# A change to a kernel

A Trainium2 kernel in raw Bass. Each change is traced through the code before it is run; then its result is given, and at the end why.

## The inputs

From the reference program:

~~~python
D_MODEL = 1024
BATCH = 1
SEQ = 2048
DEPTH = 1
DEC_BATCH = 8
DEC_SEQ = 8
PAST_LEN = 4096
PAGE_SIZE = 128
RET_HEADS = 4
RET_DK = 128
RET_DV = 128
RET_WIDTH = RET_HEADS * RET_DV
RET_CHUNK = 128
MLA_HEADS = 8
MLA_NOPE = 64
MLA_ROPE = 32
MLA_V = 64
MLA_WIDTH = MLA_HEADS * MLA_V
Q_LORA = 384
KV_LORA = 256
Q_BLOCK = 128
ROPE_BASE = 10000.0
EPS = 1e-6
N_IN = 2 * RET_HEADS * RET_DK + 2 * RET_WIDTH + Q_LORA + KV_LORA + MLA_ROPE + MLA_WIDTH + 2 * D_MODEL
kernel_name = 'retention_mla_gated_hybrid_step'
_drawn_inputs = setup_inputs
def setup_inputs(seed: int = 0) -> dict:
    key = jax.random.key(seed)
    ks = jax.random.split(key, 20)
    f32 = jnp.float32
    n_pages = PAST_LEN // PAGE_SIZE
    n_pool = (5 * DEC_BATCH * n_pages) // 4
    def nrm(k, shape, scale):
        return jax.random.normal(k, shape, f32) * scale
    x_prompt = nrm(ks[0], (BATCH, SEQ, D_MODEL), 1.0)
    x_sample = nrm(ks[1], (DEC_BATCH, DEC_SEQ, D_MODEL), 1.0)
    cache_kv_latent = nrm(ks[2], (DEPTH, n_pool, PAGE_SIZE, KV_LORA), 1.0)
    cache_k_rope = nrm(ks[3], (DEPTH, n_pool, PAGE_SIZE, MLA_ROPE), 1.0)
    state_retention = nrm(ks[4], (DEPTH, DEC_BATCH, RET_HEADS, RET_DK, RET_DV), 0.5)
    page_table = jax.random.permutation(ks[5], n_pool)[:DEC_BATCH * n_pages].reshape(DEC_BATCH, n_pages).astype(jnp.int32)
    norm_gain = 1.0 + nrm(ks[6], (DEPTH, D_MODEL), 0.02)
    w_in = nrm(ks[7], (DEPTH, D_MODEL, N_IN), D_MODEL ** -0.5)
    q_norm_gain = 1.0 + nrm(ks[8], (DEPTH, Q_LORA), 0.02)
    kv_norm_gain = 1.0 + nrm(ks[9], (DEPTH, KV_LORA), 0.02)
    w_uq = nrm(ks[10], (DEPTH, Q_LORA, MLA_HEADS * (MLA_NOPE + MLA_ROPE)), Q_LORA ** -0.5)
    w_uk = nrm(ks[11], (DEPTH, KV_LORA, MLA_HEADS, MLA_NOPE), KV_LORA ** -0.5)
    w_uv = nrm(ks[12], (DEPTH, KV_LORA, MLA_HEADS, MLA_V), KV_LORA ** -0.5)
    w_branch_ret = nrm(ks[13], (DEPTH, RET_WIDTH, D_MODEL), RET_WIDTH ** -0.5)
    w_branch_mla = nrm(ks[14], (DEPTH, MLA_WIDTH, D_MODEL), MLA_WIDTH ** -0.5)
    w_out = nrm(ks[15], (DEPTH, D_MODEL, D_MODEL), D_MODEL ** -0.5)
    final_norm_gain = 1.0 + nrm(ks[16], (D_MODEL,), 0.02)
    return {'x_prompt': x_prompt, 'x_sample': x_sample,
            'cache_kv_latent': cache_kv_latent, 'cache_k_rope': cache_k_rope,
            'state_retention': state_retention, 'page_table': page_table,
            'norm_gain': norm_gain, 'w_in': w_in, 'q_norm_gain': q_norm_gain,
            'kv_norm_gain': kv_norm_gain, 'w_uq': w_uq, 'w_uk': w_uk, 'w_uv': w_uv,
            'w_branch_ret': w_branch_ret, 'w_branch_mla': w_branch_mla, 'w_out': w_out,
            'final_norm_gain': final_norm_gain}
def setup_inputs(seed=0):
    import zlib
    import numpy as np
    out = dict(_drawn_inputs(seed))
    spreads = {}
    factors = {'cache_kv_latent': 7.208,
     'cache_k_rope': 8.0,
     'q_norm_gain': 8.0,
     'kv_norm_gain': 2.719,
     'final_norm_gain': 2.86}
    for name, (base, spread) in spreads.items():
        noise = np.random.default_rng([zlib.crc32(name.encode()), seed]).standard_normal(out[name].shape)
        drawn = base * np.exp(spread * noise) if base else spread * noise
        out[name] = __import__('jax').numpy.asarray(drawn.astype(out[name].dtype))
    for name, factor in factors.items():
        out[name] = (out[name] * factor).astype(out[name].dtype)
    return out
~~~

## The kernel

This version passes the check below. Parts that the changes do not touch are left out, as marked.

~~~python
import math
from contextlib import ExitStack
import numpy as np
import concourse.bass as bass
from concourse import mybir
F32 = mybir.dt.float32
F32R = mybir.dt.float32r
I32 = mybir.dt.int32
ALU = mybir.AluOpType
ACT = mybir.ActivationFunctionType
AX = mybir.AxisListType
ds = bass.ds
P = 128
D_MODEL, SEQ, DEC_B, DEC_T, PAST = 1024, 2048, 8, 8, 4096
PAGE = 128
RH, RD = 4, 128
NH, NOPE, ROPE, VD = 8, 64, 32, 64
QL, KL = 384, 256
QD = NOPE + ROPE
# ... lines 20 to 22 left out
NKT = D_MODEL // P
TILES = SEQ // P
# ... lines 25 to 28 left out
N_PAGES = PAST // PAGE
NEG = -1e30
def kit(nc, ctx):
# ... lines 32 to 38 left out
    def sb(name, shape, dt=F32):
        return ctx.enter_context(nc.sbuf_tensor(name, shape, dt))
    def ps(name, shape):
        return ctx.enter_context(nc.psum_tensor(name, shape, F32))
    def sem(name):
        taken.append(nc.alloc_semaphore(name))
        return taken[-1]
# ... lines 46 to 60 left out
    cp, sp = angles(ROPE)
# ... lines 62 to 84 left out
def front(nc, T):
    SEC = 4
    ST = SEQ // SEC
    PER = ST // P
# ... lines 89 to 92 left out
    NC = len(CTILES)
    QK_END, V_END, G_END = 2 * RH, NC - 24, NC - 20
    SLOTS = 2 * NC
    QC, KC = QL // P, KL // P
    CV, CQ, CK = 2 * RH, 3 * RH, 3 * RH + QC
    PE_TILE = 2 * RH + QC + KC
# ... lines 99 to 119 left out
    with ExitStack() as ctx:
        sb, ps, sem = kit(nc, ctx)
        def pair(name, shape):
            return sb(name + "_hi", shape, F32R), sb(name + "_lo", shape, F32R)
        ident, gain, ones = sb("a_ident", [P, P]), sb("a_gain", [P, NKT]), sb("a_ones", [P, 2])
# ... lines 125 to 168 left out
        st = sb("m_s", [P, RH, RD])
# ... lines 170 to 183 left out
        (first, consts, memset, halves, squared, squared_v, mean, rs, scaled, turned, h_his, h_los, w_his, w_los, z_mm, sig, z_v, z_a,
         p_in, p_hi, p_lo, pe_up) = (sem("a_" + x) for x in (
             "first consts memset halves squared squared_v mean rs scaled turned h_his h_los w_his w_los z_mm sig z_v z_a "
             "p_in p_hi p_lo pe_up").split())
        x_in, d_in = [sem(f"a_x_in{t}") for t in range(PER)], sem("a_d_in")
        w_in, z_st = [sem(f"a_w_in{u}") for u in range(2)], [sem(f"a_z_st{j}") for j in range(3)]
# ... lines 190 to 192 left out
        S = {x: sem("m_" + x) for x in names}
        zin_qk, zin_c, zin_g = (sem("m_zin_" + x) for x in "qk c g".split())
        st_ro, st_c, st_q, st_k, st_p, st_v, st_s, st_r = (sem("m_st_" + x) for x in "ro c q k p v s r".split())
        tabled, gathered = sem("d_tabled"), sem("d_gathered")
        lq_in, lq_nil, lq_hi, lq_lo, lq_q, lq_made, lq_oh, lq_ol, lq_st = (sem("l_" + x) for x in "in nil hi lo q made oh ol st".split())
        s_in, s_out = ([sem(f"d_{x}{u}") for u in range(2)] for x in ("s_in", "s_out"))
        s_high, s_low, s_cross, s_up, s_new, s_own, s_whole, vm_h, vm_l, sums, spread = (sem("d_" + x) for x in (
# ... lines 200 to 214 left out
        def stored(eng, i):
            if i >= 0:
                eng.wait_ge(z_st[i % 3], 16 * sum(2 if k < NC else 1 for k in range(i % 3, i + 1, 3)))
# ... lines 218 to 241 left out
        LAST = SLOTS * SEC + 2
# ... lines 243 to 254 left out
        def _(sp):
            def load_x(s):
                for t in range(PER):
                    if s:
                        sp.wait_ge(turned, NKT * s + 1)
                    sp.dma_start(xt[:, t], T["x_prompt"][(PER * s + t) * P:(PER * s + t + 1) * P, :]).then_inc(x_in[t], 16)
# ... lines 261 to 274 left out
            def gather(i):
# ... lines 276 to 279 left out
                rows = slice(k * PAGE, (k + 1) * PAGE)
                sp.dma_start(T["LAT"][b, rows], T["lat_pool"][ds(page, 1)].rearrange("a p c -> (a p) c")).then_inc(gathered, 16)
                sp.dma_start(T["PEK"][b, rows], T["pe_pool"][ds(page, 1)].rearrange("a p c -> (a p) c")).then_inc(gathered, 16)
# ... lines 283 to 288 left out
            def store_state(j):
                h, u = divmod(j, 2)
                sp.wait_ge(s_new, j + 1)
                sp.dma_start(T["st_s"][4 * u:4 * u + 4, h].rearrange("b d v -> d b v"), state[u]).then_inc(s_out[u], 16)
            def tile(e, k):
# ... lines 294 to 325 left out
                elif k == 5:
# ... lines 327 to 329 left out
                    if not sample:
                        done(sp, "ctl", e)
                        for x, src in ((1, pe_lo), (0, pe_hi)):
                            sp.dma_start(T["PE"][x, :, c], src[:].bitcast(F32)).then_inc(st_p, 16)
                elif k == 7:
                    done(sp, "qtl", e)
                    for x, src in enumerate((qd_hi[0:NOPE], qd_lo[0:NOPE]) if sample else (qt_hi[0:QD], qt_lo[0:QD])):
                        dst = T["QS"][x] if sample else T["QT"][:, x, :, c].rearrange("h d t -> d h t")
                        sp.dma_start(dst, src.bitcast(F32)).then_inc(st_q, 16)
                    if sample:
                        for x, src in enumerate((qd_hi, qd_lo)):
                            sp.dma_start(T["QR"][:, x], src[NOPE:QD].rearrange("r h t -> r (h t)").bitcast(F32)).then_inc(st_r, 16)
                elif k == 9 and not sample:
                    if prompt(e) % 2:
                        done(sp, "knl", e)
                        both = slice(c.start - P, c.stop)
                        for x, halves in enumerate((kn_hi, kn_lo)):
                            for y, src in enumerate(halves):
                                for o in range(2):
                                    dst = T["KT"].rearrange("(y a e) x d t -> y e x d a t", y=2, e=2)[y, o, x, :, :, both]
                                    sp.dma_start(dst, src[64 * o:64 * o + 64].bitcast(F32)).then_inc(st_k, 16)
                    done(sp, "vvl", e)
                    sp.dma_start(T["VS"][c], vs[:].bitcast(F32)).then_inc(st_v, 16)
                elif k == (30 if sample else 10):
                    done(sp, "rol", e)
                    for x, src in enumerate((ro_hi, ro_lo)):
                        sp.dma_start(T["ROT"][x, :, c].rearrange("(h p) t -> p h t", p=P), src[:, :, 0:w].bitcast(F32)).then_inc(st_ro, 16)
# ... lines 357 to 364 left out
            sp.dma_start(ident[:], T["ident"]).then_inc(first, 16)
# ... lines 366 to 371 left out
            for dst, src in ((decay[:], T["decay"][:, :, 0:P]), (keep[:], T["keep"]), (q_gain[:], T["q_norm_gain"]),
                             (kv_gain[:], T["kv_norm_gain"].to_broadcast([P, KL])), (gam[:], T["gam"]),
                             (decay_s[:], T["decay"][:, :, P:P + NS]), (keep_s[:], T["keep_dec"]), (row_of[:], T["row_of"])):
                sp.dma_start(dst, src).then_inc(consts, 16)
            for g in range(LAST):
# ... lines 377 to 386 left out
                    else:
                        sp.wait_ge(p_lo, k)
                    sp.dma_start(piece_raw(k), PIECES[k][2]).then_inc(p_in, 16)
                each_tile(g, tile)
                if 0 <= g - 8 < DEC_B * N_PAGES:
                    gather(g - 8)
                if g == LQ + 6:
                    done(sp, "rota", LQ_TILE - 1)
                    sp.dma_start(ukt_raw, T["w_ukt"]).then_inc(lq_in, 16)
                elif g == LQ + 14:
                    sp.wait_ge(lq_nil, 2)
                    sp.wait_ge(st_q, 32 * LQ_TILE)
                    for x in range(2):
# ... lines 400 to 412 stand in the diff
            sp.wait_ge(st_p, 32 * TILES)
            sp.wait_ge(st_q, 32 * (TILES + 1))
            sp.wait_ge(st_k, 64 * TILES)
            sp.wait_ge(st_v, 16 * TILES)
            sp.wait_ge(st_ro, 32 * (TILES + 1))
            for u in range(2):
                sp.wait_ge(s_out[u], 16 * RH)
            sp.wait_ge(st_s, 16)
            sp.wait_ge(st_r, 32)
            sp.wait_ge(lq_st, 16 * KC)
        def bc(ap, *shape):
            return ap.to_broadcast(list(shape))
        def over_heads(ap, heads):
# ... lines 426 to 431 left out
        def _(g_):
# ... lines 433 to 435 left out
            g_.memset(st[:], 0.0).then_inc(memset, 1)
            for x in (st_hi, st_lo):
                g_.memset(x[:].bitcast(F32), 0.0).then_inc(memset, 1)
            def power(s):
                g_.wait_ge(halves, 1)
                g_.wait_ge(mean, s + 1)
                if s == 0:
                    g_.tensor_tensor(rstd_x[0:NS, PER:PER + 1], ms[0:NS, PER:PER + 1], half[0:NS, 0:1], ALU.pow)
                else:
                    g_.wait_ge(scaled, PER * s + 1)
                g_.tensor_tensor(rstd_x[:, 0:PER], ms[:, 0:PER], half[:, 0:PER], ALU.pow).then_inc(rs, 1)
            def tile(e, k):
# ... lines 448 to 452 left out
                elif k == -4:
                    done(g_, "rota", e)
                    if e == 0:
                        g_.wait_ge(consts, 128)
                    g_.tensor_tensor(zqk, zqk, decay_s[:] if sample else decay[:], ALU.mult).then_inc(S["rotd"], 1)
                elif k == -2:
# ... lines 459 to 462 left out
                    g_.tensor_tensor(qk_lo[:, :, 0:w], zqk, qk_hi[:, :, 0:w].bitcast(F32), ALU.subtract).then_inc(S["qkl"], 1)
                elif k == -1:
                    done(g_, "cgh", e)
                    g_.tensor_tensor(cg_lo[:, :, 0:w], zcq, cg_hi[:, :, 0:w].bitcast(F32), ALU.subtract).then_inc(S["cgl"], 1)
# ... lines 467 to 474 left out
                elif k == (2 if sample else 3):
                    done(g_, "ah", e)
                    g_.tensor_tensor(a_lo[0:w, :, 0:w], am[0:w, :, 0:w], a_hi[0:w, :, 0:w].bitcast(F32), ALU.subtract).then_inc(S["al"], 1)
# ... lines 478 to 481 left out
                elif k == 7 and not sample:
                    done(g_, "sh", e)
                    g_.tensor_tensor(st_lo[:], st[:], st_hi[:].bitcast(F32), ALU.subtract).then_inc(S["sl"], 1)
                elif k == (29 if sample else 8):
                    done(g_, "roh", e)
                    g_.tensor_tensor(ro_lo[:, :, 0:w], zg[:, :, 0:w], ro_hi[:, :, 0:w].bitcast(F32), ALU.subtract).then_inc(S["rol"], 1)
# ... lines 488 to 490 left out
            def masked_values(j):
# ... lines 492 to 496 left out
                rows = bc(row_of[:, 4 * u:4 * u + 4].rearrange("p (a b) -> p a b", b=1), NS, 4, RD)
                for out, src, by in ((vm_hi, v_hi, vm_h), (vm_lo, v_lo, vm_l)):
                    g_.tensor_tensor(out, bc(src[0:NS, h:h + 1].bitcast(F32), NS, 4, RD), rows, ALU.mult).then_inc(by, 1)
# ... lines 500 to 510 left out
        def _(a):
            def square(s, n, t, x, rows, arrived):
                a.wait_ge(arrived, 16 * (s + 1))
                a.wait_ge(squared, 3 * min(s, 1) + 4 * max(s - 1, 0) + n)
                a.activation(junk_x[0:rows], x, ACT.Square, accum_out=ss[0:rows, t:t + 1]).then_inc(squared, 1)
# ... lines 516 to 558 left out
            def copy(out, src, name):
                a.activation(out, src, ACT.Copy).then_inc(S[name], 1)
# ... lines 561 to 564 left out
            def tile(e, k):
# ... lines 566 to 622 left out
                if k == 3 and not sample:
# ... lines 624 to 626 left out
                    if n:
                        a.wait_ge(st_p, 32 * n)
                    a.activation(pe_hi[:], bk[0:ROPE, B1, KL:KL + P], ACT.Copy)
                    copy(ct_hi[:, :, n % 2], bk[:, B1, 0:KL].rearrange("p (c t) -> p c t", c=KC), "cth")
                elif k == 5:
# ... lines 632 to 639 left out
                    for x in range(2):
                        out = qd_hi[0:NOPE] if sample else qt_hi[0:QD]
                        rows = slice(0, NOPE if sample else QD)
# ... lines 643 to 700 left out
            for g in range(LAST):
# ... lines 702 to 709 left out
                if k is not None:
                    a.wait_ge(p_in, 16 * (k + 1))
                    if k == 0:
                        a.wait_ge(consts, 128)
# ... lines 714 to 722 left out
                for c in range(KC):
                    if g == LQ + 22 + 2 * c:
                        a.wait_ge(lq_made, KC)
                        a.wait_ge(st_q, 32 * LQ_TILE)
                        a.activation(ql[c][:, :, 0:NS].rearrange("p b (h t) -> p h b t", h=NH),
                                     bk[:, B0 + c].rearrange("p (h b t) -> p h b t", h=NH, b=DEC_B), ACT.Copy).then_inc(lq_oh, 1)
# ... lines 729 to 732 left out
        def _(v):
# ... lines 734 to 756 left out
            def low_w(i):
                m = CTILES[i % NC][1]
                v.wait_ge(w_his, i + 1)
                low = w_hi[:, i % 2, :, m:2 * m] if i % NC == PE_TILE else w_lo[:, i % 2, :, 0:m]
# ... lines 761 to 780 left out
            def low(out, src, hi, name):
# ... lines 782 to 786 left out
            def tile(e, k):
# ... lines 788 to 862 left out
                    v.tensor_tensor(st[:], st[:], bc(gam[:].rearrange("p (a b) -> p a b", b=1), P, RH, RD), ALU.mult).then_inc(S["s2"], 1)
                elif k == 5:
                    done(v, "qth", e)
                    out, hi = (qd_lo[0:NOPE], qd_hi[0:NOPE]) if sample else (qt_lo[0:QD], qt_hi[0:QD])
                    rows = slice(0, NOPE if sample else QD)
# ... lines 868 to 895 left out
                if sample:
                    if k >= 6 and k % 2 == 0 and (k - 6) // 2 < UNITS:
                        j = (k - 6) // 2
                        v.wait_ge(s_high, j + 1)
                        v.tensor_tensor(ss_lo, state[j % 2], ss_hi.bitcast(F32), ALU.subtract).then_inc(s_low, 1)
# ... lines 901 to 936 left out
            for k in range(NKT):
                v.wait_ge(h_his, 2 * NKT)
                v.scalar_tensor_tensor(h_lo[:, k, ST:ST + NS], bk[:, 3, k * NS:(k + 1) * NS], gain[:, k:k + 1],
                                       h_hi[:, k, ST:ST + NS].bitcast(F32), ALU.mult, ALU.subtract).then_inc(h_los, 1)
            for g in range(LAST):
# ... lines 942 to 949 left out
                if k is not None:
                    v.wait_ge(p_hi, k + 1)
                    if k == 0:
                        v.wait_ge(consts, 128)
                    v.scalar_tensor_tensor(PIECES[k][1], piece_raw(k), q_gain[:, k:k + 1] if k < QC else 1.0, PIECES[k][0].bitcast(F32),
                                           ALU.mult, ALU.subtract).then_inc(p_lo, 1)
# ... lines 956 to 962 left out
                if g == LQ + 15:
                    v.wait_ge(lq_hi, 1)
                    v.tensor_tensor(ukt_lo, ukt_raw, ukt_hi.bitcast(F32), ALU.subtract).then_inc(lq_lo, 1)
                for c in range(KC):
                    if g == LQ + 23 + 2 * c:
                        v.wait_ge(lq_oh, c + 1)
                        v.tensor_tensor(ql[c][:, :, NS:2 * NS].rearrange("p b (h t) -> p h b t", h=NH),
                                        bk[:, B0 + c].rearrange("p (h b t) -> p h b t", h=NH, b=DEC_B),
                                        ql[c][:, :, 0:NS].rearrange("p b (h t) -> p h b t", h=NH).bitcast(F32),
                                        ALU.subtract).then_inc(lq_ol, 1)
# ... lines 973 to 976 left out
        def _(p):
            def turn(s, k):
# ... lines 979 to 984 left out
                else:
                    p.wait_ge(scaled, PER)
# ... lines 987 to 1031 left out
            def tile(e, k):
# ... lines 1033 to 1086 left out
                elif k == 3 and not sample:
# ... lines 1088 to 1090 left out
                    p.transpose(bk[0:ROPE, B1, KL:KL + P], ke[:], ident[:]).then_inc(S["ct"], 1)
                elif k == 4 and not sample:
# ... lines 1093 to 1096 left out
                    i.then_inc(S["st"], 1)
# ... lines 1098 to 1169 left out
            p.wait_ge(scaled, PER + 1)
# ... lines 1171 to 1174 left out
            for g in range(LAST):
                project(g)
                each_tile(g, tile)
                if g == LQ + 20:
# ... lines 1179 to 1182 left out
                    for c in range(KC):
                        for x in range(NH // 2):
                            w = slice(c * P, (c + 1) * P)
# ... lines 1186 to 1188 left out
def attend_paged(nc, T, ident, head, uv, ol):
    G, NG = 4, N_PAGES // 4
    W = G * PAGE
    NU = NG // 2 + 1
    with ExitStack() as ctx:
        sb, ps, sem = kit(nc, ctx)
        ones = sb("p_ones", [NS, P])
        hide = sb("p_hide", [NS, DEC_T])
        lat, pe = sb("p_lat", [P, 2, N_PAGES, KL]), sb("p_pe", [P, 2, N_PAGES, ROPE])
        lat_n, pe_n = sb("p_lat_n", [DEC_T, 2, KL]), sb("p_pe_n", [DEC_T, 2, ROPE])
        flip = sb("p_flip", [P, 2])
        qb = [sb(f"p_qb{u}", [P, 4, P], F32R) for u in range(2)]
        twice = [sb(f"p_twice{u}", [P, 2 * P]) for u in range(2)]
        lt = [[sb(f"p_lt{x}{u}", [P, 2, W], F32R) for x in range(2)] for u in range(2)]
        rt = [sb(f"p_rt{u}", [P, 2 * PAGE], F32R) for u in range(2)]
        low_q = sb("p_low_q", [NS, 2, W])
        sc = sb("p_sc", [P, 2, PAST // 2 + DEC_T])
        mx, nm = sb("p_mx", [P, 2, NU + 1]), sb("p_nm", [P, 2])
        prob = sb("p_prob", [P, 2, W])
        total, den, rinv, dg = sb("p_total", [P, 2, NU + 1]), sb("p_den", [NS, 1]), sb("p_rinv", [NS, 1]), sb("p_dg", [NS, NS])
        pt = [sb(f"p_pt{u}", [P, 2, G, P], F32R) for u in range(2)]
        nat = [[sb(f"p_nat{x}{u}", [P, G, KL], F32R) for x in range(2)] for u in range(3)]
        oc, rs = sb("p_oc", [P, KL]), sb("p_rs", [P, NS])
        fold, own = sb("p_fold", [P, NS]), sb("p_own", [P, 2, NH, DEC_T])
        uv_raw = lat[:, 0, 0:4].rearrange("p (c a) n -> p c (a n)", c=2)
        bk = ps("p_bank", [P, 8, 512])
        groups, units = "qk low sa two nl pv".split(), "ex tp pth ptl nhv".split()
        seqs = "nha mxn mxs nma nm tc den rcp dg of oc rs pr fh fin".split()
        thirds = "tq lth ltl".split()
        S = {x: sem("p_" + x) for x in groups + units + seqs + thirds}
# ... lines 1219 to 1225 stand in the diff
            if not (isinstance(b, int) and PER * b + j < -2):
                eng.wait_ge(S[name], PER * b + (j + 3))
        def third(eng, name, b, j, c):
            if PER * b + j >= 0:
                eng.wait_ge(S[name], 3 * PER * b + (3 * j + c + 3))
        def unit(eng, name, b, m):
            if NU * b + m >= 0:
                eng.wait_ge(S[name], NU * b + m + 3)
        def last_of(m):
            return 2 * m + 1 if m + 1 < NU else NG
        def opens(t):
            x = at(t)
            if x and (x[2] % 2 == 0):
                return x[0], x[1], x[2] // 2
        def seq(eng, name, b):
            if not (isinstance(b, int) and b < -2):
                eng.wait_ge(S[name], b + 3)
        LAG = PER + 2
        N = PER * DEC_B
        def at(t):
            b, j = divmod(t, PER)
            return (b, b % 2, j) if 0 <= t < N else None
        def ended(t):
            x = at(t)
            return x[0] if x and x[2] == NG else None
        def parity(u, j):
            return (PER * u + j) % 2
        def keys(j):
# ... lines 1254 to 1264 stand in the diff
                else:
                    sp.wait_ge(q_nil, b + 1)
                sp.dma_start(qb[u][:, 0:2].bitcast(F32), T["QL"][b]).then_inc(q_in[u], 16)
                for k in range(G):
                    sp.dma_start(qb[u][ROPE * k:ROPE * k + ROPE, 2 + k // 2].rearrange("r (x n) -> r x n", x=2).bitcast(F32), T["QR"][:, :, b * NS:(b + 1) * NS]).then_inc(q_in[u], 16)
            def load(b, u):
                for j in range(NG):
                    if j == 1:
# ... lines 1273 to 1281 stand in the diff
                sp.dma_start(pe_n[:, u], T["pe_s"][ds(b * DEC_T, DEC_T), :]).then_inc(zin[u][NG], 16)
            load(0, 0)
            load(1, 1)
            for r in range(1, DEC_B // 2):
                load(2 * r, 0)
                load(2 * r + 1, 1)
            for x in range(2):
                sp.dma_start(head[x][0:NOPE].bitcast(F32), T["KT"][0, x]).then_inc(head_in, 16)
                sp.dma_start(head[x][NOPE:QD].bitcast(F32), T["PE"][x]).then_inc(head_in, 16)
                sp.dma_start(head[2 + x][0:QD].bitcast(F32), T["QT"][0, x]).then_inc(head_in, 16)
            grp(sp, "nl", DEC_B - 2, NG)
            sp.dma_start(uv_raw, T["w_uv"].rearrange("(c p) n -> p c n", p=P)).then_inc(uv_in, 16)
            sp.wait_ge(head_in, 96)
        @block.gpsimd
        def _(g):
            for u in range(2):
                g.memset(qb[u][:, 2:4].bitcast(F32), 0.0).then_inc(q_nil, 1)
            g.memset(ones[:], 1.0).then_inc(ready, 1)
            def copy_keys(b, u, j):
                g.wait_ge(zin[u][j], 32 * (b // 2 + 1))
                third(g, "tq", b, j - 2, 0)
                two = twice[parity(u, j)]
                if j < NG:
                    src = pe[:, u, j * G:(j + 1) * G].rearrange("p k (x r) -> p k x r", x=1).to_broadcast([P, G, 2, ROPE])
                    g.tensor_copy(two[:].rearrange("p (k x r) -> p k x r", k=G, x=2), src).then_inc(S["two"], 1)
                else:
                    src = pe_n[:, u:u + 1].to_broadcast([DEC_T, 4, ROPE])
# ... lines 1309 to 1314 stand in the diff
                    g.wait_ge(S["nha"], NG // 2 * b + j // 2 + 3)
                else:
                    unit(g, "nhv", b, j // 2)
                g.tensor_tensor(nat[t % 3][1][0:rows, 0:n], src, nat[t % 3][0][0:rows, 0:n].bitcast(F32), ALU.subtract).then_inc(S["nl"], 1)
            copy_keys(0, 0, 0)
            copy_keys(0, 0, 1)
            for t in range(N + LAG):
                x = at(t + 2)
                if x:
                    copy_keys(*x)
                x = at(t - LAG + 1)
                if x:
                    values_low(*x)
        def side(u, m):
# ... lines 1329 to 1334 stand in the diff
                s = parity(u, j)
                rw = 2 * PAGE if j < NG else DEC_T
                grp(a, "qk", b, j - 2)
                third(a, "tq", b, j, 0)
                a.activation(rt[s][:, 0:rw], bk[:, 2, 0:rw], ACT.Copy, scale=flip[:, 0:1]).then_inc(S["lth"], 1)
                for c in range(2):
                    third(a, "tq", b, j, 1 + c)
                    a.activation(lt[s][0][:, c, 0:w], bk[:, c, 0:w], ACT.Copy).then_inc(S["lth"], 1)
            def exps(b, u, m):
                rows, w = (P, W) if m + 1 < NU else (NS, DEC_T)
                s = side(u, m)
                if b == 0 and m == 0:
                    a.wait_ge(ready, 3)
                if m == 0:
                    seq(a, "nm", b)
                    seq(a, "den", b - 2)
                unit(a, "tp", b, m - 2)
                a.activation(prob[0:rows, s, 0:w], sc[0:rows, u, m * W:m * W + w], ACT.Exp, bias=nm[0:rows, u:u + 1],
                             accum_out=total[0:rows, u, m:m + 1]).then_inc(S["ex"], 1)
            def probs_high(b, u, m):
                s = side(u, m)
                unit(a, "tp", b, m)
                bb, mm = divmod(NU * b + m - 2, NU)
                grp(a, "pv", bb, last_of(mm))
                if m + 1 < NU:
                    a.activation(pt[s][:, :, :, 0:NS].rearrange("p g k q -> p k g q"),
                                 bk[:, 5].rearrange("p (k g q) -> p k g q", k=G, g=2), ACT.Copy).then_inc(S["pth"], 1)
                else:
                    a.activation(pt[s][0:DEC_T, 0, 0, 0:NS], bk[0:DEC_T, 5, 0:NS], ACT.Copy).then_inc(S["pth"], 1)
            def values_high(b, u, j):
                third(a, "tq", b, j, 2)
                grp(a, "pv", b, j - 3)
                a.activation(nat[j % 3][0][:], lat[:, u, j * G:(j + 1) * G], ACT.Copy).then_inc(S["nha"], 1)
            def low_rows(b, u, j):
                w, n = keys(j)
                s = parity(u, j)
                grp(a, "qk", b, j)
                grp(a, "sa", b, j - 2)
                a.activation(low_q[:, s, 0:w], bk[64:128, 3 + s, 0:w], ACT.Copy).then_inc(S["low"], 1)
            keys_high(0, 0, 0)
            for t in range(N + LAG + 2):
# ... lines 1376 to 1382 stand in the diff
                    grp(a, "pv", b, NG)
                    seq(a, "of", b - 1)
                    a.activation(oc[:], bk[:, 6, 0:KL], ACT.Copy).then_inc(S["oc"], 1)
                if opens(t - LAG):
                    probs_high(*opens(t - LAG))
                if opens(t - LAG + 1):
                    exps(*opens(t - LAG + 1))
                x = at(t - LAG + 1)
                if x and x[2] % 2:
                    values_high(*x)
                if at(t):
                    low_rows(*at(t))
        @block.vector
        def _(v):
            v.wait_ge(consts, 48)
            for e in range(2):
                v.tensor_copy(fold[NS * e:NS * e + NS], ident[NS * e:NS * e + NS, NS * e:NS * e + NS]).then_inc(ready, 1)
            def keys_low(b, u, j):
                w, n = keys(j)
                s = parity(u, j)
                rw = 2 * PAGE if j < NG else DEC_T
                third(v, "lth", b, j, 0)
                v.scalar_tensor_tensor(rt[s][:, 0:rw], bk[:, 2, 0:rw], flip[:, 1:2], rt[s][:, 0:rw].bitcast(F32), ALU.mult,
                                       ALU.add).then_inc(S["ltl"], 1)
                for c in range(2):
                    third(v, "lth", b, j, 1 + c)
                    v.tensor_tensor(lt[s][1][:, c, 0:w], bk[:, c, 0:w], lt[s][0][:, c, 0:w].bitcast(F32), ALU.subtract).then_inc(S["ltl"], 1)
            def values_high(b, u, j):
                w, n = keys(j)
                rows = P if j < NG else DEC_T
                src = lat[:, u, j * G:(j + 1) * G] if j < NG else lat_n[:, u:u + 1]
# ... lines 1414 to 1419 stand in the diff
                if m + 1 < NU:
                    low, high = (pt[s][:, :, :, e * NS:e * NS + NS].rearrange("p g k q -> p k g q") for e in (1, 0))
                    v.tensor_tensor(low, bk[:, 5].rearrange("p (k g q) -> p k g q", k=G, g=2), high.bitcast(F32),
                                    ALU.subtract).then_inc(S["ptl"], 1)
                else:
                    v.tensor_tensor(pt[s][0:DEC_T, 0, 0, NS:2 * NS], bk[0:DEC_T, 5, 0:NS], pt[s][0:DEC_T, 0, 0, 0:NS].bitcast(F32),
                                    ALU.subtract).then_inc(S["ptl"], 1)
            def whole(b, u, j):
                w, n = keys(j)
                s = parity(u, j)
                grp(v, "low", b, j)
                m, e = divmod(j, 2)
                unit(v, "ex", b - 2, m)
                rows = slice(e * NS, e * NS + NS)
                dst = sc[rows, u, m * W:m * W + w]
                if j == 0:
                    seq(v, "nm", b - 2)
                if j < NG:
                    v.tensor_tensor_reduce(dst, bk[0:NS, 3 + s, 0:w], low_q[:, s, 0:w], 1.0, -3e38, ALU.add, ALU.max,
                                           mx[rows, u, m:m + 1]).then_inc(S["sa"], 1)
                else:
                    v.tensor_tensor(dst, bk[0:NS, 3 + s, 0:w], low_q[:, s, 0:w], ALU.add).then_inc(masked, 1)
                    grp(v, "sa", b, NG - 1)
                    v.tensor_reduce(mx[0:NS, u, NU:NU + 1], mx[NS:P, u, 0:NG // 2], AX.X, ALU.max).then_inc(S["mxn"], 1)
                    v.wait_ge(masked, b + 1)
                    v.tensor_tensor(dst, dst, hide[:], ALU.add).then_inc(S["sa"], 1)
                    grp(v, "sa", b, j)
                    v.tensor_reduce(mx[0:NS, u, m:m + 1], dst, AX.X, ALU.max).then_inc(S["mxs"], 1)
                    seq(v, "mxn", b)
                    seq(v, "mxs", b)
                    unit(v, "ex", b - 2, NU - 1)
                    v.tensor_reduce(nm[0:NS, u:u + 1], mx[0:NS, u], AX.X, ALU.max, negate=True).then_inc(S["nma"], 1)
                    v.tensor_reduce(nm[NS:P, u:u + 1], mx[0:NS, u], AX.X, ALU.max, negate=True).then_inc(S["nm"], 1)
            def inverse(b, u):
                unit(v, "ex", b, NU - 1)
                v.tensor_reduce(total[0:NS, u, NU:NU + 1], total[NS:P, u, 0:NG // 2], AX.X, ALU.add).then_inc(S["tc"], 1)
                seq(v, "rcp", b - 1)
                seq(v, "tc", b)
                v.tensor_reduce(den[:], total[0:NS, u], AX.X, ALU.add).then_inc(S["den"], 1)
                seq(v, "den", b)
                seq(v, "dg", b - 1)
                v.reciprocal(rinv[:], den[:]).then_inc(S["rcp"], 1)
                seq(v, "rcp", b)
# ... lines 1463 to 1473 stand in the diff
                                rs[:].rearrange("p (c h t) -> p c h t", c=1, h=NH).to_broadcast([P, 2, NH, DEC_T]),
                                ALU.mult).then_inc(S["pr"], 1)
                seq(v, "pr", b)
                high, low = (ol[:, x, :, :, b * DEC_T:(b + 1) * DEC_T] for x in range(2))
                v.tensor_copy(high, own[:]).then_inc(S["fh"], 1)
                seq(v, "fh", b)
                v.tensor_tensor(low, own[:], high.bitcast(F32), ALU.subtract).then_inc(S["fin"], 1)
            keys_low(0, 0, 0)
            for t in range(N + LAG + 2):
                x = at(t + 1)
                if x:
                    keys_low(*x)
                if opens(t - LAG + 1):
                    values_high(*at(t - LAG + 1))
                if opens(t - LAG):
                    probs_low(*opens(t - LAG))
                if at(t):
                    whole(*at(t))
                b = ended(t - LAG)
                if b is not None:
                    inverse(b, b % 2)
                b = ended(t - LAG - 2)
                if b is not None:
                    result(b)
        @block.tensor
        def _(p):
            p.wait_ge(consts, 48)
            p.wait_ge(ready, 3)
            def turn(b, u, j):
                third(p, "ltl", b, j - 1, 0)
                p.wait_ge(zin[u][j], 32 * (b // 2 + 1))
                grp(p, "two", b, j)
                two = twice[parity(u, j)]
                if j < NG:
                    for k in range(2):
                        i = p.transpose(bk[:, 2, k * PAGE:(k + 1) * PAGE], two[:, k * P:(k + 1) * P], ident[:])
                else:
                    i = p.transpose(bk[:, 2, 0:DEC_T], two[0:DEC_T, 0:P], ident[0:DEC_T, 0:DEC_T])
                i.then_inc(S["tq"], 1)
                for c in range(2):
                    third(p, "ltl", b, j - 1, 1 + c)
                    if j < NG:
                        for k in range(G):
                            i = p.transpose(bk[:, c, k * PAGE:(k + 1) * PAGE], lat[:, u, j * G + k, c * P:(c + 1) * P], ident[:])
                    else:
                        i = p.transpose(bk[:, c, 0:DEC_T], lat_n[:, u, c * P:(c + 1) * P], ident[0:DEC_T, 0:DEC_T])
                    i.then_inc(S["tq"], 1)
            def scores(b, u, j):
# ... lines 1522 to 1524 left out
                third(p, "ltl", b, j, 2)
                grp(p, "sa", b, j - 2)
# ... lines 1527 to 1532 left out
                                 start=False, stop=(k == n - 1))
                i.then_inc(S["qk"], 1)
            def turn_probs(b, u, m):
                s = side(u, m)
                unit(p, "ex", b, m)
                unit(p, "ptl", b, m - 1)
                if m + 1 < NU:
                    for k in range(G):
                        i = p.transpose(bk[:, 5, k * P:(k + 1) * P], prob[:, s, k * PAGE:(k + 1) * PAGE], ident[:])
                else:
                    i = p.transpose(bk[0:DEC_T, 5, 0:NS], prob[0:NS, s, 0:DEC_T], ident[0:NS, 0:NS])
                i.then_inc(S["tp"], 1)
            def values(b, u, j):
                w, n = keys(j)
# ... lines 1547 to 1553 stand in the diff
                    for x in range(2):
                        i = p.matmul(bk[:, 6, 0:KL], pt[s][0:rows, j % 2, k], nat[j % 3][x][0:rows, k], start=(j + k + x == 0),
                                     stop=(j == NG and x == 1))
                i.then_inc(S["pv"], 1)
            def result(b):
                seq(p, "oc", b)
                seq(p, "fin", b - 1)
                for c in range(2):
                    p.matmul(bk[:, 7, c * NS:(c + 1) * NS], oc[:, c * P:(c + 1) * P], fold[:], start=True, stop=True)
                seq(p, "dg", b)
                p.matmul(bk[:, 7, 2 * NS:3 * NS], ones[:], dg[:], start=True, stop=True).then_inc(S["of"], 1)
            turn(0, 0, 0)
            for t in range(N + LAG + 2):
# ... lines 1567 to 1569 left out
                if opens(t - LAG):
                    turn_probs(*opens(t - LAG))
# ... lines 1572 to 1576 left out
                b = ended(t - LAG - 2)
                if b is not None:
                    result(b)
                if at(t - LAG - 1):
                    values(*at(t - LAG - 1))
def attend(nc, T, early, ident, head, vt0, w_raw, uv, ol):
    G = 4
    NGR = TILES // G + 1
    HS = TILES // 2
    PAIR = 2 * HS
    LATE = 8
    with ExitStack() as ctx:
        sb, ps, sem = kit(nc, ctx)
        kt = [[t[0:QD] for t in head[0:2]], [sb(f"t_kt{x}", [QD, SEQ], F32R) for x in range(2)]]
        qt = [[t[0:QD] for t in head[2:4]], [sb(f"t_qt{x}", [QD, SEQ], F32R) for x in range(2)]]
        vt = [vt0[:].rearrange("p (t v) -> p t v", v=2 * VD), sb("t_vt", [P, TILES, 2 * VD], F32R)]
        prob = sb("t_prob", [P, 2, NGR, G * P])
        pt = sb("t_pt", [P, 4, G, 2, P], F32R)
        hide = sb("t_hide", [P, G * P])
        mx, nm = sb("t_mx", [P, 2, NGR]), sb("t_nm", [P, 2, 2])
        total = sb("t_total", [P, NH, TILES, TILES // G])
        den, rinv = sb("t_den", [P, NH * TILES]), sb("t_rinv", [P, P])
# ... lines 1599 to 1604 left out
        by_group, by_tile, by_step = "qk mxs ex tp hi lo".split(), "nm".split(), "pv oc ad".split()
        CR = {**{x: 10 for x in by_group}, **{x: 4 for x in by_tile}, **{x: PAIR for x in by_step}}
        S = {x: sem("t_" + x) for x in CR}
        zin = [sem(f"t_zin{u}") for u in range(2)]
        vin, ready = [sem(f"t_vin{u}") for u in range(2)], sem("t_ready")
        gate_in, made, gated, ao_h, ao_l, ao_st, ro_in, first_in, joined, opened = (sem("t_" + x) for x in "gate_in made gated ao_h ao_l ao_st ro_in first_in joined opened".split())
        stored = [sem(f"t_stored{x}") for x in range(2)]
        w_in, w_high, w_low, hide_in = sem("t_w_in"), sem("t_w_high"), sem("t_w_low"), sem("t_hide_in")
        added, flipped, inverted, kept = sem("t_added"), sem("t_flipped"), sem("t_inverted"), sem("t_kept")
# ... lines 1614 to 1640 left out
        def _(sp):
            sp.dma_start(hide[:], T["hide"]).then_inc(hide_in, 16)
            for x in S:
                sp.sem_inc(S[x], CR[x])
            def load(r, u):
                step_done(sp, "pv", r, HS * (u + 1) - 1 - PAIR)
                h = 2 * r + u
                for x in range(2) if h else ():
                    sp.dma_start(kt[u][x][0:NOPE].bitcast(F32), T["KT"][h, x]).then_inc(zin[u], 16)
                    sp.dma_start(kt[u][x][NOPE:QD].bitcast(F32), T["PE"][x]).then_inc(zin[u], 16)
                    sp.dma_start(qt[u][x][:].bitcast(F32), T["QT"][h, x]).then_inc(zin[u], 16)
# ... lines 1652 to 1682 left out
        def _(g):
            g.memset(total[:], 0.0).then_inc(ready, 1)
            def fetch(i):
                w, src, c = early[i]
# ... lines 1687 to 1690 left out
                g.dma_start(w_raw[:], T[src][c * P:(c + 1) * P, :].rearrange("(a p) n -> p a n", p=P)).then_inc(w_in, 16)
            def split(i):
                w, src, c = early[i]
                g.wait_ge(w_in, 16 * i + 16)
                g.tensor_copy(w[0], w_raw[:]).then_inc(w_high, 1)
                g.wait_ge(w_high, i + 1)
                g.tensor_tensor(w[1], w_raw[:], w[0].bitcast(F32), ALU.subtract).then_inc(w_low, 1)
                g.wait_ge(w_low, i + 1)
# ... lines 1699 to 1714 left out
        def _(a):
            def step(r, g, first, mid, last):
# ... lines 1717 to 1723 left out
                def exps(e, k0=0, k1=NGR):
# ... lines 1725 to 1727 left out
                    tile_done(a, "nm", r, g + 1, e)
                    for j in range(lo + k0, min(hi, lo + k1)):
# ... lines 1730 to 1733 left out
                        a.activation(prob[:, s, j, 0:n], bk[:, j, 0:n], ACT.Exp, bias=nm[:, s, e:e + 1],
                                     accum_out=total[:, h, t, first_k // G:first_k // G + 1]).then_inc(S["ex"], 1)
# ... lines 1736 to 1740 left out
                def out_copy():
# ... lines 1742 to 1745 left out
                    a.activation(ot[:, n % 2], bk[:, 7].rearrange("p (e x q) -> p e x q", e=2, x=2)[:, :, 1], ACT.Copy).then_inc(S["oc"], 1)
# ... lines 1747 to 1766 left out
            a.wait_ge(ready, 1)
            over(a, step, sample_gate)
        @block.vector
        def _(v):
            def step(r, g, first, mid, last):
                def low(j):
# ... lines 1773 to 1775 left out
                    v.tensor_tensor(pt[:, c % 4, 0:n, 1], bk[:, 5 + c % 2, 0:n * P].rearrange("p (m q) -> p m q", q=P),
                                    pt[:, c % 4, 0:n, 0].bitcast(F32), ALU.subtract).then_inc(S["lo"], 1)
                s = (g + 1) % 2
                def peak(j):
# ... lines 1780 to 1782 left out
                        tile_done(v, "nm", r, g - 1, 1)
                    if k0 + n == t + 1:
                        x = bk[:, j, 0:n * P]
                        v.tensor_tensor_reduce(x, x, hide[:, (G - n) * P:G * P], 1.0, -3e38, ALU.add, ALU.max,
                                               mx[:, s, j:j + 1]).then_inc(S["mxs"], 1)
                    else:
                        v.tensor_reduce(mx[:, s, j:j + 1], bk[:, j, 0:n * P], AX.X, ALU.max).then_inc(S["mxs"], 1)
                    b0, b1 = of_tile(g + 1, e)
                    if j + 1 == b1:
                        group_done(v, "mxs", r, g + 1, j)
                        group_done(v, "ex", r, g - 1, NGR - 1)
                        v.tensor_reduce(nm[:, s, e:e + 1], mx[:, s, b0:b1], AX.X, ALU.max, negate=True).then_inc(S["nm"], 1)
# ... lines 1795 to 1798 left out
                if not first and mid:
                    group_done(v, "ex", r, g, NGR - 1)
                    v.tensor_reduce(den[:], total[:].rearrange("p h t k -> p (h t) k"), AX.X, ALU.add).then_inc(added, 1)
# ... lines 1802 to 1823 left out
            def sample_gate():
# ... lines 1825 to 1830 left out
                v.tensor_tensor(ao_lo.bitcast(F32R), ao, ao_hi, ALU.subtract).then_inc(ao_l, 1)
# ... lines 1832 to 1838 left out
        def _(p):
# ... lines 1840 to 1845 left out
            def step(r, g, first, mid, last):
                def scores(j):
# ... lines 1848 to 1850 left out
                    if j == 0 and (g + 1) % HS == 0:
                        loads = r + (g + 1) // PAIR + u
                        if loads:
                            p.wait_ge(zin[u], 16 * 6 * loads)
# ... lines 1855 to 1857 left out
                    i.then_inc(S["qk"], 1)
                def turn(j):
# ... lines 1860 to 1864 left out
                    i.then_inc(S["tp"], 1)
                def values(g, j):
# ... lines 1867 to 1879 left out
                    if j == NGR - 1:
                        i.then_inc(S["pv"], 1)
# ... lines 1882 to 1907 left out
def merge(nc, T, wr, wm, wo_hi, ro0, gm):
    W = 2 * P
# ... lines 1910 to 1913 left out
    with ExitStack() as ctx:
        sb, ps, sem = kit(nc, ctx)
# ... lines 1916 to 1933 left out
        S = {k: sem("y_" + k) for k in per}
# ... lines 1935 to 1964 left out
        def _(sp):
            for k in per:
                sp.sem_inc(S[k], CR[k])
            def weights(i):
                c = 2 * i
                src = "w_out"
# ... lines 1971 to 1996 left out
            def load(n):
# ... lines 1998 to 2000 left out
                for k in range(DC):
                    if k >= 2 or n:
                        at(sp, "mul", n, k - 2)
                    for e in range(2):
                        rows = MG0 + e * D_MODEL + k * P
# ... lines 2006 to 2034 left out
                    g.tensor_tensor(rstd[0:p, :], ms[0:p, :], half[0:p, :], ALU.pow).then_inc(S["rs"], 1)
# ... lines 2036 to 2105 left out
                    v.scalar_tensor_tensor(x, x, rstd[0:p, :], fgain[0:p, :], ALU.mult, ALU.mult).then_inc(S["fin"], 1)
# ... lines 2107 to 2148 left out
def hybrid_step(nc, T):
# ... lines 2150 to 2152 left out
        T[name] = nc.dram_tensor("between_" + name, shape, F32).ap()
    front(nc, T)
    with ExitStack() as ctx:
# ... lines 2156 to 2158 left out
        ident = sb("k_ident", [P, P])
# ... lines 2160 to 2194 left out
    arrays, T = {}, {}
    for name, x in ins.items():
        a = arrays[f"in_{name}"] = _np.ascontiguousarray(x)
        T[name] = nc.dram_tensor(f"in_{name}", a.shape, _mybir.dt.from_np(a.dtype), kind="ExternalInput").ap()
    for name, shape, _ in OUTS:
        T[name] = nc.dram_tensor(f"out_{name}", shape, _mybir.dt.float32, kind="ExternalOutput").ap()
# ... lines 2201 to 2203 left out
~~~

## The check

Each version is built for the chip and then run in the instruction-level simulator with its race detector on. The run must end, and the outputs must be finite and agree with the reference within bounds. A version can fail by a data race, a semaphore race, a deadlock, NaN or inf, wrong values, a read of memory that it has not written, or a refusal by the build. The simulator fills memory that was never written with NaN and refuses most reads of bytes that still belong to an earlier tile.

## Change 1, to the kernel above

~~~diff
--- before.py
+++ after.py
@@ -400,13 +400,14 @@
                         for e in range(2):
                             pairs = T["QS"][x].rearrange("d (a e) t -> d e a t", e=2)
                             sp.dma_start(qz[x][NOPE * e:NOPE * e + NOPE, :, e].bitcast(F32), pairs[:, e]).then_inc(lq_q, 16)
+                elif g == LAST - 4:
+                    sp.wait_ge(S["s2"], TILES)
+                    sp.dma_start(T["st_p"].rearrange("h d v -> d h v"), st[:]).then_inc(st_s, 16)
                 elif g == LQ + 28:
                     sp.wait_ge(lq_ol, KC)
                     for c in range(KC):
                         sp.dma_start(T["QL"][:, :, c].rearrange("b p n -> p b n"), ql[c][:].bitcast(F32)).then_inc(lq_st, 16)
             sp.wait_ge(gathered, 32 * DEC_B * N_PAGES)
-            sp.wait_ge(S["s2"], TILES)
-            sp.dma_start(T["st_p"].rearrange("h d v -> d h v"), st[:]).then_inc(st_s, 16)
             for k in range(3):
                 stored(sp, NC * SEC - 1 - k)
             sp.wait_ge(st_c, 32 * (TILES + 1))
@@ -1219,7 +1220,8 @@
         zin = [[sem(f"p_zin{u}{j}") for j in range(NG + 1)] for u in range(2)]
         q_in, q_nil = [sem(f"p_q_in{u}") for u in range(2)], sem("p_q_nil")
         head_in, uv_in, uv_high, uv_low = (sem("p_" + x) for x in "head_in uv_in uv_high uv_low".split())
-        consts, ready, masked = sem("p_consts"), sem("p_ready"), sem("p_masked")
+        consts, ready, masked, low_v = sem("p_consts"), sem("p_ready"), sem("p_masked"), sem("p_low_v")
+        SHARED = [2, 4, 6]
         block = ctx.enter_context(nc.Block())
         PER = NG + 1
         def grp(eng, name, b, j):
@@ -1254,11 +1256,14 @@
             return (W, G) if j < NG else (DEC_T, 1)
         @block.sync
         def _(sp):
+            def keys_in(b, u, j):
+                rows = slice(j * W, (j + 1) * W)
+                sp.dma_start(lat[:, u, j * G:(j + 1) * G], T["LAT"][b, rows].rearrange("(p k) c -> p k c", k=G)).then_inc(zin[u][j], 16)
+                sp.dma_start(pe[:, u, j * G:(j + 1) * G], T["PEK"][b, rows].rearrange("(p k) r -> p k r", k=G)).then_inc(zin[u][j], 16)
+            for j in range(2):
+                keys_in(0, 0, j)
             for x in S:
                 sp.sem_inc(S[x], 2)
-            sp.dma_start(ident[:], T["ident"]).then_inc(consts, 16)
-            sp.dma_start(hide[:], T["hide_dec"]).then_inc(consts, 16)
-            sp.dma_start(flip[:], T["flip"]).then_inc(consts, 16)
             def queries(b, u):
                 if b >= 2:
                     grp(sp, "qk", b - 2, NG)
@@ -1273,9 +1278,8 @@
                         queries(b, u)
                     if b >= 2:
                         grp(sp, "nl", b - 2, j)
-                    rows = slice(j * W, (j + 1) * W)
-                    sp.dma_start(lat[:, u, j * G:(j + 1) * G], T["LAT"][b, rows].rearrange("(p k) c -> p k c", k=G)).then_inc(zin[u][j], 16)
-                    sp.dma_start(pe[:, u, j * G:(j + 1) * G], T["PEK"][b, rows].rearrange("(p k) r -> p k r", k=G)).then_inc(zin[u][j], 16)
+                    if b or j >= 2:
+                        keys_in(b, u, j)
                 if b >= 2:
                     grp(sp, "nl", b - 2, NG)
                 sp.dma_start(lat_n[:, u], T["lat_s"][ds(b * DEC_T, DEC_T), :]).then_inc(zin[u][NG], 16)
@@ -1309,6 +1313,8 @@
                     g.tensor_copy(two[0:DEC_T, 0:P].rearrange("p (x r) -> p x r", x=4), src).then_inc(S["two"], 1)
             def values_low(b, u, j):
                 w, n = keys(j)
+                if b == DEC_B - 1 and j in SHARED:
+                    return
                 rows, t = P if j < NG else DEC_T, PER * b + j
                 src = lat[:, u, j * G:(j + 1) * G] if j < NG else lat_n[:, u:u + 1]
                 if j % 2:
@@ -1329,6 +1335,9 @@
             return (NU * u + m) % 2
         @block.scalar
         def _(a):
+            a.dma_start(ident[:], T["ident"]).then_inc(consts, 16)
+            a.dma_start(flip[:], T["flip"]).then_inc(consts, 16)
+            a.dma_start(hide[:], T["hide_dec"]).then_inc(consts, 16)
             a.wait_ge(consts, 48)
             def keys_high(b, u, j):
                 w, n = keys(j)
@@ -1376,7 +1385,7 @@
                 if at(t + 1):
                     keys_high(*at(t + 1))
                 b = ended(t - LAG - 2)
-                if b == DEC_B - 2:
+                if t == N + LAG:
                     a.wait_ge(uv_in, 16)
                     a.activation(uv[:, 0], uv_raw, ACT.Copy).then_inc(uv_high, 1)
                 if b is not None:
@@ -1414,6 +1423,9 @@
                 third(v, "tq", b, j, 2)
                 grp(v, "pv", b, j - 3)
                 v.tensor_copy(nat[j % 3][0][0:rows, 0:n], src).then_inc(S["nhv"], 1)
+                if b == DEC_B - 1 and j in SHARED:
+                    unit(v, "nhv", b, j // 2)
+                    v.tensor_tensor(nat[j % 3][1][:], src, nat[j % 3][0][:].bitcast(F32), ALU.subtract).then_inc(low_v, 1)
             def probs_low(b, u, m):
                 s = side(u, m)
                 unit(v, "pth", b, m)
@@ -1463,11 +1475,11 @@
                 seq(v, "of", b - 1)
                 v.tensor_scalar(dg[:], ident[0:NS, 0:NS], rinv[:], None, ALU.mult).then_inc(S["dg"], 1)
             def result(b):
-                seq(v, "of", b)
-                seq(v, "fin", b - 1)
                 if b == DEC_B - 1:
                     v.wait_ge(uv_high, 1)
                     v.tensor_tensor(uv[:, 1], uv_raw, uv[:, 0].bitcast(F32), ALU.subtract).then_inc(uv_low, 1)
+                seq(v, "of", b)
+                seq(v, "fin", b - 1)
                 v.tensor_copy(rs[:], bk[:, 7, 2 * NS:3 * NS]).then_inc(S["rs"], 1)
                 seq(v, "rs", b)
                 v.tensor_tensor(own[:], bk[:, 7, 0:2 * NS].rearrange("p (c h t) -> p c h t", c=2, h=NH),
@@ -1547,7 +1559,12 @@
                 s = side(u, j // 2)
                 rows = P if j < NG else DEC_T
                 unit(p, "ptl", b, j // 2)
-                grp(p, "nl", b, j)
+                if b == DEC_B - 1 and j in SHARED:
+                    p.wait_ge(low_v, SHARED.index(j) + 1)
+                elif b == DEC_B - 1:
+                    p.wait_ge(S["nl"], PER * b + j + 3 - sum(x < j for x in SHARED))
+                else:
+                    grp(p, "nl", b, j)
                 if j == 0:
                     seq(p, "oc", b - 1)
                 for k in range(n):
~~~

### Trace

1. Hunks in order.
   - front, sp: the `st` store to `T["st_p"]` moves from after the loop to `g == LAST - 4`. Touches `S["s2"]`, `st_s`.
   - attend_paged setup: new semaphore `low_v`, list `SHARED = [2, 4, 6]`.
   - sp: `keys_in`; groups 0 and 1 of batch 0 load first; three constant DMAs leave sp.
   - `load`: skips those two groups.
   - gpsimd `values_low`: returns early for batch 7, j in SHARED (`S["nl"]`).
   - scalar: issues the `ident`, `flip`, `hide` DMAs on `consts`.
   - scalar: the `uv` copy moves to `t == N + LAG`.
   - vector `values_high`: writes `nat[j % 3][1]` and increments `low_v`.
   - vector `result`: the `uv` subtract moves ahead of the `of` and `fin` waits.
   - tensor `values`: new waits on `low_v` or a reduced `nl` count.

2. The `st` store. `sp.wait_ge(S["s2"], TILES)` keeps its old threshold, so the data it covers is the same 16th update of `st`. The later toucher shown, gpsimd `st_lo[:], st[:]` at k 7, only reads. `st_s` still receives one 16, and the end still has `sp.wait_ge(st_s, 16)`.

3. Can sp block at `LAST - 4` for an update that needs sp's own later work? sp handles `rol` of the last prompt tile at k 10, and that must fall at g of at most LAST-1. If k advances with g, as `each_tile(g, tile)` suggests, k 4 of that tile is at most LAST-7 and k 7 at most LAST-4. The update of `st` lies between tensor's k 4 (`S["st"]`) and gpsimd's k 7 read. The new wait comes after `each_tile(g, tile)` in the same trip, so sp's work for that g has already been issued. No cycle appears. The body of `each_tile` is left out.

4. Can the new `elif` shadow `g == LQ + 28`? Only if LQ equals LAST-32. The section widths give 42 column tiles (5280 columns, with the 32-wide one separate), so SLOTS is 84 and LAST is 338; the clash needs LQ exactly 306. LQ's line is left out. No printed line shows a clash.

5. Early key loads. N_PAGES is 32, G 4, NG 8, PER 9, NU 5, W 512. `keys_in(0, 0, 0)` and `keys_in(0, 0, 1)` add 32 each to `zin[0][0]` and `zin[0][1]`. In `load(0, 0)`, `if b or j >= 2` skips exactly j 0 and 1, while `queries` still runs at j 1. `load(1, 1)` has b 1 and loads all. So `zin` counts reach 32*(b//2+1) with no double load. The source `T["LAT"]` was completed by `sp.wait_ge(gathered, 32 * DEC_B * N_PAGES)` in front. Moving ahead of `sem_inc` matters to no reader: these loads wait on nothing in S.

6. Constants from scalar. Three DMAs add 48 to `consts`; scalar, vector and tensor wait for 48, the full total, so no partial count can satisfy them. The Trainium skill's DMA page says the activation queue may issue plain DMAs, and that only the full increment means landed data; 48 of 48 meets that. The DMAs precede scalar's own wait, so it does not block itself. sp no longer touches them, and gpsimd reads none of the three.

7. Counts of `nl`. S starts at 2. Batches 0 to 6 add 63, giving 65. For batch 7 gpsimd increments at j 0, 1, 3, 5, 7, 8: values 66, 67, 68, 69, 70, 71. Tensor waits for 63+j+3 minus the smaller SHARED members: j 0: 66; j 1: 67; j 3: 69-1=68; j 5: 71-2=69; j 7: 73-3=70; j 8: 74-3=71. All match. sp's `nl` waits are for batches 0 to 5, and `DEC_B - 2` at NG is 54+8+3=65, reached before any skip.

8. Counts of `low_v`. It is outside S, so it starts at 0. Vector runs `values_high` only through `opens`, which requires even j, so 2, 4, 6 each occur, in that order. Tensor waits for `SHARED.index(j) + 1`: 1, 2, 3. Only vector increments it.

9. Does the new subtract read its own high half too early? `unit(v, "nhv", b, j // 2)` at b 7, j 2 asks 35+1+3=39. Increments up to and including that copy: 2+35+2=39. Closed; j 4 gives 40, j 6 gives 41. The Trainium skill's VectorE page says the drain does not make same-engine read-after-write safe, and this semaphore wait is what it requires. Operands: `src` is [128,4,256] fp32 in SBUF, the output an F32R tensor of that shape, all starting at partition 0.

10. Does that write overrun a reader of `nat[j % 3][1]`? For j 2 the slot is 2; its previous user is batch 6, j 8 (t 62, 62%3=2). `grp(v, "pv", 7, -1)` waits for 65, which is exactly pv increment 62+1 plus 2. For j 4 it awaits j 1, for j 6 j 3. Each such `pv` followed tensor's `nl` wait, so gpsimd's earlier write is ordered as well.

11. The next writers. gpsimd at j 5 writes slot 2 after `nha`; scalar's `values_high` for j 5 waited for pv of j 2, which waited `low_v` 1. j 7 follows pv of j 4 the same way. j 8 goes through vector's `nhv` and pv of j 5. Tensor's read of the high half at j 2 is covered because `low_v` follows the completed `nhv`. No race remains here.

12. Can vector stall everyone? `values_high(7, 2)` occurs at t 75 (index 65). Its pv wait is on values of index 62, issued by tensor at t 74; that wait was already there. The only added wait is vector's own preceding instruction, so no new cycle.

13. The `uv` copy. N is 72 and LAG 11, so `t == 83` lies in the range 0 to 84. Vector's `result(7)` is at t 84 (84-13=71, j 8). Scalar at 83 waits `uv_in`, which sp issues after nl 65. That needs batch 6 only, and sp's earlier `load(7, 1)` waits on batch 5. Scalar's later work at 83 or 84 is not needed for it. `uv_raw` aliases `lat[:, 0, 0:4]`; batch 7 uses u 1, so nothing overwrites it, and the later copy only lengthens its life.

14. The `uv` subtract moved ahead of `of` still waits `uv_high` 1. That depends on scalar at t 83, whose `oc` for batch 7 comes later at t 84. Scalar does not wait on `uv_low` there, and `of` needs `oc` and `dg`; `dg` was produced by `inverse` earlier. No loop. Vector reads SBUF operands and writes `uv[:, 1]` once.

15. Weighing: no fault in the printed lines. The riskiest new access is vector's write of `nat[j % 3][1]`, closed by `grp(v, "pv", b, j - 3)` and tensor's `low_v` wait; the reduced `nl` counts match at every j. What is left is the unseen slot LQ and the `each_tile` schedule around `LAST - 4`. The forecast is a pass.

Verdict before the run: it passes the check (chance of passing: 88 in 100).

### Result

The version failed with a semaphore race.

~~~text
SemaphoreRace: Activation (I-17789) waits for semaphore $126 p_tq >= 3, which can be met by SP (I-17170) (incremented it to 2), PE (I-19947) (incremented it to 3) and also by PE (I-19947) (incremented it to 3), PE (I-19951) (incremented it to 4), PE (I-19955) (incremented it to 5): on hardware the wait may pass after either.
~~~

## Trying a fix

Activation waits for `p_tq` at 3. SP's `sem_inc(S[x], 2)` gives 2 and PE's first turn the third; without SP, PE's three increments for group 0 also give 3. Before the change, every `consts` and `zin` load followed `sem_inc`. Change 1 issues `keys_in(0, 0, j)` first and takes the constants off sp, so neither completion orders PE after SP's increments. The wait on `two` does not help: `two` is incremented before `tq` in S. Step 5 dismissed the order because the loads wait on nothing in S, but consumers of `zin` increment S. A repair must put all increments of S behind SP's. Moving the two loads after `sem_inc` does so for gpsimd's first `two` and PE's first `tq` alike, without another semaphore.

~~~diff
--- before.py
+++ after.py
@@ -1261,8 +1261,8 @@
                 sp.dma_start(lat[:, u, j * G:(j + 1) * G], T["LAT"][b, rows].rearrange("(p k) c -> p k c", k=G)).then_inc(zin[u][j], 16)
                 sp.dma_start(pe[:, u, j * G:(j + 1) * G], T["PEK"][b, rows].rearrange("(p k) r -> p k r", k=G)).then_inc(zin[u][j], 16)
+            for x in S:
+                sp.sem_inc(S[x], 2)
             for j in range(2):
                 keys_in(0, 0, j)
-            for x in S:
-                sp.sem_inc(S[x], 2)
             def queries(b, u):
                 if b >= 2:
~~~

Both gpsimd and PE wait for `zin[0][0]` before their first increments of S; that load is now issued after every `sem_inc`. Scalar and vector first increment S behind PE's `tq`, so the order reaches them too. No count, tile or semaphore changes, and the constants stay on scalar. The remaining risk is a later fault that this message hid, in the batch 7 `nl` and `low_v` counts or the moved `uv` copy; recounting finds none. Chance of passing: 90 in 100.

The patched version passed the check.

The run confirms that the order of these lines was the fault, for the check only, since the patched version was not run on a chip. The patch cures it by restoring the old order between SP's offsets and the first increments by the other engines. It gives up one part of the change: the first two groups' loads no longer go out ahead of the offset loop. The constants stay on scalar. The sentence "A repair must put all increments of S behind SP's" asks for more than the rule needs: for the reported wait it is enough that PE's second and third increments of `tq` come after SP's offset and PE's first, or after the wait itself.

## Why change 1 failed

The deciding rule is that an increment which a wait did not count is safe when it is ordered after that wait, or after the increments that the wait counted; ordered after neither, it races if it can help meet the wait without all of the counted ones, as in the message. The message shows the check applying that rule to an offset as to any other increment.

Before the change two arrivals protected these lines. PE waited for `consts` at 48 and for `zin[u][j]`, and `sp` issued both sets of DMAs after its offset loop. Either arrival was enough to place the offset first.

From the code, a chip would likely be unharmed (not run): each printed `S` semaphore has one producer besides the offset, and a late offset only lowers the count, so a wait passes later, never early. On that inference the patch restores an order that the check requires, and no result on a chip would change.

The trace in hindsight. Step 5 went wrong: "Moving ahead of `sem_inc` matters to no reader: these loads wait on nothing in S." It asked what the loads wait on, not what their completion releases.

Step 6 checked that 48 is the full total on `consts`, but not that the wait also carried `sp`'s earlier `sem_inc` to scalar, vector and tensor; with scalar issuing the DMAs it carries nothing from `sp`. Step 7's "S starts at 2" took the offset as an initial value, though it is an instruction on another engine.

Listing the increments of `tq`, with what orders PE's second and third after SP's offset or after scalar's first wait on `tq`, would have shown the gap. Step 15's "no fault in the printed lines" falls with these. The recounts in steps 7 to 10 of `nl`, `low_v`, `nhv` and `pv` hold, and the patched version keeps them.

To carry over. When DMAs are moved to another queue or ahead of semaphore offsets, list what their completion waits used to order besides the data. For each wait, check that every increment it does not count is ordered after the wait or after the increments it counts, or cannot help meet the wait without all of the counted ones, the offset included, even where a late offset could only delay the wait. Placing the offset before the producer's first increment is one way to get this.
